# Query projection: per-head sums of squares formed from tile pairs added on the vector engine

A Trainium2 kernel in raw Bass, reviewed for correctness before it was run.

## The reference

~~~python
import jax, jax.numpy as jnp
from jax import lax
import numpy as np
D_MODEL = 1024
BATCH = 1
SEQ = 1024
DEPTH = 1
DEC_BATCH = 8
DEC_SEQ = 16
PAST_LEN = 128
CHUNK = 64
EPS = 1e-6
NEG_INF = -1e30
GDN_HEADS = 4
GDN_DK = 128
GDN_DV = 128
GDN_CONV = 4
GDN_QK = GDN_HEADS * GDN_DK
GDN_V = GDN_HEADS * GDN_DV
GDN_CONV_CH = 2 * GDN_QK + GDN_V
SWA_HEADS = 4
SWA_KV_HEADS = 2
SWA_GROUP = SWA_HEADS // SWA_KV_HEADS
SWA_HD = 64
WINDOW = 128
WIN_CHUNKS = WINDOW // CHUNK
SWA_Q = SWA_HEADS * SWA_HD
SWA_KV = SWA_KV_HEADS * SWA_HD
SC_WIDTH = 256
SC_CONV = 3
MEM_TOKENS = 256
MEM_HEADS = 4
MEM_HD = D_MODEL // MEM_HEADS
D_FF = 2816
FFN_CONV = 3
IN_SIZES = (GDN_CONV_CH, GDN_V, GDN_HEADS, GDN_HEADS, SWA_Q, SWA_KV, SWA_KV, SC_WIDTH, SC_WIDTH, SC_WIDTH)
D_IN = GDN_CONV_CH + GDN_V + 2 * GDN_HEADS + SWA_Q + 2 * SWA_KV + 3 * SC_WIDTH
MIX_WIDTH = GDN_V + SWA_Q + SC_WIDTH
kernel_name = "hymba_gdn_swa_shortconv_streaming_step"
def rmsnorm(x, g):
    xf = x.astype(jnp.float32)
    y = xf * lax.rsqrt(jnp.mean(xf * xf, axis=-1, keepdims=True) + EPS)
    return (y * g.astype(jnp.float32)).astype(x.dtype)
def l2norm(x):
    xf = x.astype(jnp.float32)
    return (xf * lax.rsqrt(jnp.sum(xf * xf, axis=-1, keepdims=True) + EPS)).astype(x.dtype)
def split_cols(a, sizes):
    out, o = [], 0
    for s in sizes:
        out.append(a[..., o:o + s])
        o += s
    return out
def causal_dwconv(x, buf, w):
    W = w.shape[0]
    T = x.shape[1]
    xp = jnp.concatenate([buf.astype(x.dtype), x], axis=1)
    y = xp[:, 0:T] * w[0]
    for i in range(1, W):
        y = y + xp[:, i:i + T] * w[i]
    return y, xp[:, T:]
def gated_delta(q, k, v, g, beta, S0):
    B, T, H, dk = q.shape
    dv = v.shape[-1]
    C = CHUNK if T % CHUNK == 0 else T
    N = T // C
    def blk(a):
        a = a.reshape((B, N, C, H) + a.shape[3:])
        return jnp.moveaxis(a, (1, 3), (0, 2))
    qf, kf, vf = (blk(a).astype(jnp.float32) for a in (q, k, v))
    gc = jnp.cumsum(blk(g).astype(jnp.float32), axis=-1)
    bt = blk(beta).astype(jnp.float32)
    idx = jnp.arange(C)
    strict = idx[:, None] > idx[None, :]
    incl = idx[:, None] >= idx[None, :]
    diff = gc[..., :, None] - gc[..., None, :]
    dec_strict = jnp.exp(jnp.where(strict, diff, NEG_INF))
    dec_incl = jnp.exp(jnp.where(incl, diff, NEG_INF))
    kk = jnp.einsum('nbhid,nbhjd->nbhij', kf, kf)
    lower = bt[..., :, None] * kk * dec_strict + jnp.eye(C, dtype=jnp.float32)
    rhs = jnp.concatenate([bt[..., None] * vf, (bt * jnp.exp(gc))[..., None] * kf], axis=-1)
    sol = lax.linalg.triangular_solve(lower, rhs, left_side=True, lower=True, unit_diagonal=True)
    u0, wk = sol[..., :dv], sol[..., dv:]
    qk = jnp.einsum('nbhid,nbhjd->nbhij', qf, kf) * dec_incl
    qg = qf * jnp.exp(gc)[..., None]
    kd = kf * jnp.exp(gc[..., -1:] - gc)[..., None]
    gl = jnp.exp(gc[..., -1])
    def step(S, xs):
        u0c, wc, qkc, qgc, kdc, glc = xs
        u = u0c - jnp.einsum('bhck,bhkv->bhcv', wc, S)
        o = jnp.einsum('bhck,bhkv->bhcv', qgc, S) + jnp.einsum('bhij,bhjv->bhiv', qkc, u)
        S = glc[..., None, None] * S + jnp.einsum('bhck,bhcv->bhkv', kdc, u)
        return S, o
    S, o = lax.scan(step, S0.astype(jnp.float32), (u0, wk, qk, qg, kd, gl))
    o = jnp.moveaxis(o, (0, 2), (1, 3)).reshape(B, T, H, dv)
    return o, S
def sink_probs(s, sinks):
    sk = sinks.astype(jnp.float32).reshape(SWA_KV_HEADS, SWA_GROUP)[:, :, None, None]
    m = jnp.maximum(jnp.max(s, axis=-1, keepdims=True), sk)
    p = jnp.exp(s - m)
    return p / (jnp.sum(p, axis=-1, keepdims=True) + jnp.exp(sk - m))
def swa_prompt(q, k, v, sinks):
    B, T = q.shape[:2]
    N = T // CHUNK
    qb = q.reshape(B, N, CHUNK, SWA_KV_HEADS, SWA_GROUP, SWA_HD)
    def band(a):
        ab = a.reshape(B, N, CHUNK, SWA_KV_HEADS, SWA_HD)
        ap = jnp.pad(ab, ((0, 0), (WIN_CHUNKS, 0), (0, 0), (0, 0), (0, 0)))
        return jnp.concatenate([ap[:, i:i + N] for i in range(WIN_CHUNKS + 1)], axis=2)
    kb, vb = band(k), band(v)
    key_chunk = jnp.arange(N)[:, None] + jnp.arange(WIN_CHUNKS + 1)[None, :] - WIN_CHUNKS
    valid = jnp.repeat(key_chunk >= 0, CHUNK, axis=1)
    s = jnp.einsum('bnqhgd,bnkhd->bnhgqk', qb, kb, preferred_element_type=jnp.float32) * (SWA_HD ** -0.5)
    s = jnp.where(valid[None, :, None, None, None, :], s, NEG_INF)
    p = sink_probs(s, sinks).astype(v.dtype)
    o = jnp.einsum('bnhgqk,bnkhd->bnqhgd', p, vb)
    return o.reshape(B, T, SWA_Q)
def swa_sample(q, k, v, k_past, v_past, sinks):
    B, T = q.shape[:2]
    qg = q.reshape(B, T, SWA_KV_HEADS, SWA_GROUP, SWA_HD)
    kk = jnp.concatenate([k_past.astype(k.dtype), k], axis=1)
    vv = jnp.concatenate([v_past.astype(v.dtype), v], axis=1)
    s = jnp.einsum('bqhgd,bkhd->bhgqk', qg, kk, preferred_element_type=jnp.float32) * (SWA_HD ** -0.5)
    p = sink_probs(s, sinks).astype(v.dtype)
    o = jnp.einsum('bhgqk,bkhd->bqhgd', p, vv)
    return o.reshape(B, T, SWA_Q)
def memory_kv(mem, lw):
    B, M, _ = mem.shape
    m = rmsnorm(mem, lw['mem_in_norm_g'])
    k = rmsnorm((m @ lw['w_mk']).reshape(B, M, MEM_HEADS, MEM_HD), lw['mem_k_norm_g'])
    v = (m @ lw['w_mv']).reshape(B, M, MEM_HEADS, MEM_HD)
    return k, v
def memory_attend(hn, mem_k, mem_v, lw):
    B, T, _ = hn.shape
    q = rmsnorm((hn @ lw['w_mq']).reshape(B, T, MEM_HEADS, MEM_HD), lw['mem_q_norm_g'])
    s = jnp.einsum('bqhd,bkhd->bhqk', q, mem_k.astype(q.dtype), preferred_element_type=jnp.float32) * (MEM_HD ** -0.5)
    p = jax.nn.softmax(s, axis=-1).astype(hn.dtype)
    o = jnp.einsum('bhqk,bkhd->bqhd', p, mem_v.astype(hn.dtype)).reshape(B, T, D_MODEL)
    return o @ lw['w_mo']
def trunk_layer(x, mem_k, mem_v, gdn_S0, gdn_buf, sc_buf, ffn_buf, swa_k_past, swa_v_past, lw):
    B, T, _ = x.shape
    xn = rmsnorm(x, lw['norm_mix_g'])
    (qkv_raw, z, a, b, sq, sk, sv, sc_b, sc_c, sc_h) = split_cols(xn @ lw['w_in'], IN_SIZES)
    qkv, gdn_buf_new = causal_dwconv(qkv_raw, gdn_buf, lw['w_gdn_conv'])
    qkv = jax.nn.silu(qkv)
    gq, gk, gv = split_cols(qkv, (GDN_QK, GDN_QK, GDN_V))
    gq = l2norm(gq.reshape(B, T, GDN_HEADS, GDN_DK)) * (GDN_DK ** -0.5)
    gk = l2norm(gk.reshape(B, T, GDN_HEADS, GDN_DK))
    gv = gv.reshape(B, T, GDN_HEADS, GDN_DV)
    log_decay = -jnp.exp(lw['gdn_a_log'].astype(jnp.float32)) * jax.nn.softplus(
        a.astype(jnp.float32) + lw['gdn_dt_bias'].astype(jnp.float32))
    beta = jax.nn.sigmoid(b.astype(jnp.float32))
    go, S = gated_delta(gq, gk, gv, log_decay, beta, gdn_S0)
    go = rmsnorm(go, lw['gdn_norm_g']) * jax.nn.silu(z.astype(jnp.float32).reshape(B, T, GDN_HEADS, GDN_DV))
    out_a = go.reshape(B, T, GDN_V).astype(x.dtype)
    sq = rmsnorm(sq.reshape(B, T, SWA_HEADS, SWA_HD), lw['swa_q_norm_g'])
    sk = rmsnorm(sk.reshape(B, T, SWA_KV_HEADS, SWA_HD), lw['swa_k_norm_g'])
    sv = sv.reshape(B, T, SWA_KV_HEADS, SWA_HD)
    if swa_k_past is None:
        out_b = swa_prompt(sq, sk, sv, lw['swa_sinks'])
    else:
        out_b = swa_sample(sq, sk, sv, swa_k_past, swa_v_past, lw['swa_sinks'])
    cu, sc_buf_new = causal_dwconv(sc_c * sc_h, sc_buf, lw['w_sc_conv'])
    out_c = sc_b * cu
    h = x + jnp.concatenate([out_a, out_b, out_c], axis=-1) @ lw['w_o']
    h = h + memory_attend(rmsnorm(h, lw['norm_mem_g']), mem_k, mem_v, lw)
    u, ffn_buf_new = causal_dwconv(rmsnorm(h, lw['norm_ffn_g']) @ lw['w_up'], ffn_buf, lw['w_ffn_conv'])
    ug, uv = split_cols(u, (D_FF, D_FF))
    h = h + (jax.nn.silu(ug) * uv) @ lw['w_down']
    return h, S.astype(x.dtype), gdn_buf_new, sc_buf_new, ffn_buf_new, sk, sv
def setup_inputs(seed: int = 0) -> dict:
    key = jax.random.key(seed)
    ks = iter(jax.random.split(key, 48))
    def nrm(shape, scale=1.0):
        return jax.random.normal(next(ks), shape, jnp.float32) * scale
    def dense(shape):
        return nrm(shape, shape[-2] ** -0.5)
    def gain(shape):
        return 1.0 + nrm(shape, 0.02)
    swa_buf = min(WINDOW, PAST_LEN)
    dt = jnp.exp(jax.random.uniform(next(ks), (DEPTH, GDN_HEADS), jnp.float32, np.log(1e-3), np.log(1e-1)))
    inputs = {
        'x_prompt': nrm((BATCH, SEQ, D_MODEL)),
        'x_sample': nrm((DEC_BATCH, DEC_SEQ, D_MODEL)),
        'mem_prompt': nrm((BATCH, MEM_TOKENS, D_MODEL)),
        'state_gdn': nrm((DEPTH, DEC_BATCH, GDN_HEADS, GDN_DK, GDN_DV), 0.1),
        'state_gdn_conv': nrm((DEPTH, DEC_BATCH, GDN_CONV - 1, GDN_CONV_CH)),
        'cache_swa_k': nrm((DEPTH, DEC_BATCH, swa_buf, SWA_KV_HEADS, SWA_HD)),
        'cache_swa_v': nrm((DEPTH, DEC_BATCH, swa_buf, SWA_KV_HEADS, SWA_HD)),
        'state_sc_conv': nrm((DEPTH, DEC_BATCH, SC_CONV - 1, SC_WIDTH)),
        'cache_mem_k': nrm((DEPTH, DEC_BATCH, MEM_TOKENS, MEM_HEADS, MEM_HD)),
        'cache_mem_v': nrm((DEPTH, DEC_BATCH, MEM_TOKENS, MEM_HEADS, MEM_HD)),
        'state_ffn_conv': nrm((DEPTH, DEC_BATCH, FFN_CONV - 1, 2 * D_FF)),
        'norm_mix_g': gain((DEPTH, D_MODEL)),
        'w_in': dense((DEPTH, D_MODEL, D_IN)),
        'w_gdn_conv': nrm((DEPTH, GDN_CONV, GDN_CONV_CH), GDN_CONV ** -0.5),
        'gdn_a_log': jnp.log(jax.random.uniform(next(ks), (DEPTH, GDN_HEADS), jnp.float32, 1.0, 16.0)),
        'gdn_dt_bias': dt + jnp.log(-jnp.expm1(-dt)),
        'gdn_norm_g': gain((DEPTH, GDN_DV)),
        'swa_q_norm_g': gain((DEPTH, SWA_HD)),
        'swa_k_norm_g': gain((DEPTH, SWA_HD)),
        'swa_sinks': nrm((DEPTH, SWA_HEADS), 0.5),
        'w_sc_conv': nrm((DEPTH, SC_CONV, SC_WIDTH), SC_CONV ** -0.5),
        'w_o': dense((DEPTH, MIX_WIDTH, D_MODEL)),
        'norm_mem_g': gain((DEPTH, D_MODEL)),
        'mem_in_norm_g': gain((DEPTH, D_MODEL)),
        'w_mq': dense((DEPTH, D_MODEL, D_MODEL)),
        'w_mk': dense((DEPTH, D_MODEL, D_MODEL)),
        'w_mv': dense((DEPTH, D_MODEL, D_MODEL)),
        'mem_q_norm_g': gain((DEPTH, MEM_HD)),
        'mem_k_norm_g': gain((DEPTH, MEM_HD)),
        'w_mo': dense((DEPTH, D_MODEL, D_MODEL)),
        'norm_ffn_g': gain((DEPTH, D_MODEL)),
        'w_up': dense((DEPTH, D_MODEL, 2 * D_FF)),
        'w_ffn_conv': nrm((DEPTH, FFN_CONV, 2 * D_FF), FFN_CONV ** -0.5),
        'w_down': dense((DEPTH, D_FF, D_MODEL)),
    }
    return inputs
def reference(x_prompt, x_sample, mem_prompt,
              state_gdn, state_gdn_conv, cache_swa_k, cache_swa_v, state_sc_conv,
              cache_mem_k, cache_mem_v, state_ffn_conv,
              norm_mix_g, w_in, w_gdn_conv, gdn_a_log, gdn_dt_bias, gdn_norm_g,
              swa_q_norm_g, swa_k_norm_g, swa_sinks, w_sc_conv, w_o,
              norm_mem_g, mem_in_norm_g, w_mq, w_mk, w_mv, mem_q_norm_g, mem_k_norm_g, w_mo,
              norm_ffn_g, w_up, w_ffn_conv, w_down):
    hp, hs = x_prompt, x_sample
    Bp, Tp, _ = x_prompt.shape
    keep = min(WINDOW, Tp)
    p_S, p_gb, p_sk, p_sv, p_sb, p_mk, p_mv, p_fb = [], [], [], [], [], [], [], []
    s_S, s_gb, s_sk, s_sv, s_sb, s_fb = [], [], [], [], [], []
    for l in range(DEPTH):
        lw = {
            'norm_mix_g': norm_mix_g[l], 'w_in': w_in[l], 'w_gdn_conv': w_gdn_conv[l],
            'gdn_a_log': gdn_a_log[l], 'gdn_dt_bias': gdn_dt_bias[l], 'gdn_norm_g': gdn_norm_g[l],
            'swa_q_norm_g': swa_q_norm_g[l], 'swa_k_norm_g': swa_k_norm_g[l], 'swa_sinks': swa_sinks[l],
            'w_sc_conv': w_sc_conv[l], 'w_o': w_o[l], 'norm_mem_g': norm_mem_g[l],
            'mem_in_norm_g': mem_in_norm_g[l], 'w_mq': w_mq[l], 'w_mk': w_mk[l], 'w_mv': w_mv[l],
            'mem_q_norm_g': mem_q_norm_g[l], 'mem_k_norm_g': mem_k_norm_g[l], 'w_mo': w_mo[l],
            'norm_ffn_g': norm_ffn_g[l], 'w_up': w_up[l], 'w_ffn_conv': w_ffn_conv[l], 'w_down': w_down[l],
        }
        mk, mv = memory_kv(mem_prompt, lw)
        dt_p = hp.dtype
        hp, S, gb, sb, fb, sk, sv = trunk_layer(
            hp, mk, mv,
            jnp.zeros((Bp, GDN_HEADS, GDN_DK, GDN_DV), dt_p),
            jnp.zeros((Bp, GDN_CONV - 1, GDN_CONV_CH), dt_p),
            jnp.zeros((Bp, SC_CONV - 1, SC_WIDTH), dt_p),
            jnp.zeros((Bp, FFN_CONV - 1, 2 * D_FF), dt_p),
            None, None, lw)
        p_S.append(S); p_gb.append(gb); p_sb.append(sb); p_fb.append(fb)
        p_sk.append(sk[:, Tp - keep:]); p_sv.append(sv[:, Tp - keep:])
        p_mk.append(mk); p_mv.append(mv)
        hs, S, gb, sb, fb, sk, sv = trunk_layer(
            hs, cache_mem_k[l], cache_mem_v[l], state_gdn[l], state_gdn_conv[l],
            state_sc_conv[l], state_ffn_conv[l], cache_swa_k[l], cache_swa_v[l], lw)
        s_S.append(S); s_gb.append(gb); s_sb.append(sb); s_fb.append(fb)
        s_sk.append(sk); s_sv.append(sv)
    y_prompt, y_sample = hp, hs
    p_state_gdn = jnp.stack(p_S)
    p_state_gdn_conv = jnp.stack(p_gb)
    p_cache_swa_k = jnp.stack(p_sk)
    p_cache_swa_v = jnp.stack(p_sv)
    p_state_sc_conv = jnp.stack(p_sb)
    p_cache_mem_k = jnp.stack(p_mk)
    p_cache_mem_v = jnp.stack(p_mv)
    p_state_ffn_conv = jnp.stack(p_fb)
    s_state_gdn = jnp.stack(s_S)
    s_state_gdn_conv = jnp.stack(s_gb)
    s_swa_k_new = jnp.stack(s_sk)
    s_swa_v_new = jnp.stack(s_sv)
    s_state_sc_conv = jnp.stack(s_sb)
    s_state_ffn_conv = jnp.stack(s_fb)
    return (y_prompt, y_sample,
            p_state_gdn, p_state_gdn_conv, p_cache_swa_k, p_cache_swa_v, p_state_sc_conv,
            p_cache_mem_k, p_cache_mem_v, p_state_ffn_conv,
            s_state_gdn, s_state_gdn_conv, s_swa_k_new, s_swa_v_new, s_state_sc_conv, s_state_ffn_conv)
_drawn_inputs = setup_inputs
def setup_inputs(seed=0):
    import zlib
    import numpy as np
    out = dict(_drawn_inputs(seed))
    spreads = {}
    factors = {'gdn_norm_g': 5.068,
     'swa_q_norm_g': 8.0,
     'swa_k_norm_g': 2.791,
     'swa_sinks': 64.0,
     'norm_mem_g': 8.0,
     'mem_in_norm_g': 2.904,
     'mem_q_norm_g': 8.0,
     'mem_k_norm_g': 2.764,
     'norm_ffn_g': 2.805}
    for name, (base, spread) in spreads.items():
        noise = np.random.default_rng([zlib.crc32(name.encode()), seed]).standard_normal(out[name].shape)
        drawn = base * np.exp(spread * noise) if base else spread * noise
        out[name] = __import__('jax').numpy.asarray(drawn.astype(out[name].dtype))
    for name, factor in factors.items():
        out[name] = (out[name] * factor).astype(out[name].dtype)
    return out
~~~

## The kernel before

This version passed the check below.

Parts that the change does not touch are left out, as marked.

~~~python
from contextlib import ExitStack
import concourse.bass as bass
from concourse import mybir
F32 = mybir.dt.float32
F32R = mybir.dt.float32r
ALU = mybir.AluOpType
ACT = mybir.ActivationFunctionType
AX = mybir.AxisListType
P = 128
D = 1024
KD = D // P
TP = 1024
NB, TB = 8, 16
TS = NB * TB
T = TP + TS
NT = T // P
PT = TP // P
NP = 3
TC = T // NP
PP = TP - 2 * TC
HEADS = 4
HW = HEADS * P
CONV_CH = 1536
WIDTH = 3336
EPS = 1e-6
NEG = -1e30
FF = 2816
NF = FF // P
MEM = 256
SWA_HD = 64
V_MIX, V_MEM, V_MIN, V_FFN, V_MQ, V_GN, V_SQ, V_SK, V_GC, V_SC, V_FC = 0, 8, 16, 24, 32, 34, 35, 36, 37, 85, 91
V_ALL = V_FC + 3 * 2 * NF
# ... lines 33 to 46 left out
class Ctx:
    def __init__(self, nc, stack):
        self.nc, self.stack = nc, stack
    def sb(self, name, shape, dt=F32, side="left"):
        return self.stack.enter_context(self.nc.sbuf_tensor(name, shape, dt, side=side))
    def psum(self, name, shape, dt=F32):
        return self.stack.enter_context(self.nc.psum_tensor(name, shape, dt))
    def sem(self, name):
        return self.stack.enter_context(self.nc.semaphore(name))
# ... lines 56 to 83 left out
def stepper(pool, sem):
# ... lines 85 to 90 left out
    return step
def same_block(nc, step, out, ones, k):
    s = 1 << k
    v = out.rearrange("p (b c) -> p b c", c=s)
# ... lines 95 to 120 left out
class NormParts:
    GROUP, RING = 3, 4
    def __init__(self, nc, C, ph, tag, src, sums, gain_col, hi, lo, xn, banks):
        self.nc, self.C, self.src, self.sums, self.gain_col = nc, C, src, sums, gain_col
        self.hi, self.lo, self.banks = hi, lo, banks
# ... lines 126 to 129 left out
    def factors(self):
        self.nc.scalar.activation(self.root[:], self.sums[:], ACT.Sqrt, scale=1.0 / D, bias=self.C.eps[:, 0:1]
                                  ).then_inc(self.rooted, 1)
    def inverse(self, dve):
        dve.wait_ge(self.rooted, 1)
        self.nc.vector.reciprocal(self.inv[:], self.root[:]).then_inc(self.inverted, 1)
        dve.wait_ge(self.inverted, 1)
    def scale(self, dve, g):
        if g >= 2:
# ... lines 139 to 184 left out
class InputNorm(NormParts):
    SPREAD = {0: 3, 1: 4, 2: 5, 8: 6, 9: 7, 10: 8}
    def __init__(self, nc, C, ph, src, hi, lo, xn, banks, squares, landed, ready):
        super().__init__(nc, C, ph, "nx", src, C.h_sums, V_MIX, hi, lo, xn, banks)
        self.squares, self.landed, self.ready = squares, landed, ready
        self.summed, self.vec_copied = ph.sem("nx_summed"), ph.sem("nx_vec_copied")
    def square(self, act, t):
        act.wait_ge(self.landed[t], 16)
        if t:
            act.wait_ge(self.summed, t)
        self.nc.scalar.activation(self.squares, self.src[:, t, :], ACT.Square, accum_out=self.sums[:, t:t + 1]
                                  ).then_inc(self.summed, 1)
    def lengths(self, act, g):
        ts = slice(g * self.GROUP, (g + 1) * self.GROUP)
        act.wait_ge(self.summed, (g + 1) * self.GROUP)
        self.nc.scalar.activation(self.root[:, ts], self.sums[:, ts], ACT.Sqrt, scale=1.0 / D, bias=self.C.eps[:, 0:1]
                                  ).then_inc(self.rooted, 1)
    def scale(self, dve, g):
        ts = slice(g * self.GROUP, (g + 1) * self.GROUP)
        dve.wait_ge(self.rooted, g + 1)
        self.nc.vector.reciprocal(self.inv[:, ts], self.root[:, ts]).then_inc(self.inverted, 1)
        dve.wait_ge(self.inverted, g + 1)
        super().scale(dve, g)
    def on_scalar(self, act):
# ... lines 209 to 230 left out
class FeatureWeights:
    RING = 2
# ... lines 233 to 248 left out
    def high_first(self, nc, act, n):
        self.wait(act, n)
        nc.scalar.activation(self.hi[:, n], self.raw[:, n], ACT.Copy).then_inc(self.high, 1)
    def low_parts(self, nc, pool, n_tiles):
        for n in range(n_tiles):
            pool.wait_ge(self.high, n + 1)
# ... lines 255 to 280 left out
SPILL = {**{("z", h): h for h in range(HEADS)}, ("swa_q", 0): 4, ("swa_q", 1): 5, ("swa_k", 0): 6, ("swa_v", 0): 7,
         ("sc_b", 0): 8, ("sc_b", 1): 9}
B32 = 32
E_ALL = NT
GROUPS = ((PT, NT), (0, 4), (4, PT))
ROOM = 6736
KK_AT = {(0, 2): (0, 1), (1, 1): (2, 3), (1, 2): (4,), (2, 0): (5,), (2, 1): (6, 7), (2, 2): (8,)}
# ... lines 288 to 339 left out
def in_projection(nc, C, A, O, M, hi, lo, weights, spill, scratch, x_tiles):
    tiles = column_tiles()
    n_tiles = len(tiles)
    RING = weights.RING
# ... lines 344 to 349 left out
    FIRST = convs[0][0]
    COVER = convs[-1][0] + 1
    L4, L3 = xp_len(4), xp_len(3)
    with C.phase() as ph:
        w_hi, w_lo, high, split = weights.hi, weights.lo, weights.high, weights.split
        R = M["blocks"]
# ... lines 356 to 455 left out
        def _(pe):
# ... lines 457 to 484 left out
            def turn_state(m):
                W = 3 if m < 2 else 4
# ... lines 487 to 509 left out
            def sum_squares(r):
                pe.wait_ge(squared, r + 1)
                if r:
                    pe.wait_ge(logged, r)
                for p in range(NP):
                    ins = nc.tensor.matmul(sums[:, p, 0:TC], C.ones[:], R.squares[:, p * TC:p * TC + TC], start=True, stop=True)
                ins.then_inc(summed, 1)
            def kk(e):
                pe.wait_ge(normed, HEADS)
# ... lines 519 to 560 left out
            for n, (kind, i, cols) in enumerate(tiles):
                rows = sum(c for _, c in cols)
                pe.wait_ge(split, n + 1)
                for piece in range(NP):
# ... lines 565 to 569 left out
                    for k in range(KD):
                        if n == 0:
                            norm.before_product(pe, piece, k)
                        for m, (w, x) in enumerate(((w_hi, hi), (w_hi, lo), (w_lo, hi))):
                            ins = nc.tensor.matmul(banks[0:rows, piece, 0:TC], w[:, n % 2, k, 0:rows],
                                                   x[:, k, piece * TC:piece * TC + TC], start=(k == 0 and m == 0),
                                                   stop=(k == KD - 1 and m == 2))
                    ins.then_inc(projected, 1)
                    beside(n, piece)
        def pieces(n):
            return [(p, p * TC, TC if p < 2 else PP) for p in range(NP)]
        @block.scalar
        def _(act):
            def weights_high(n):
                rows = sum(c for _, c in tiles[n][2])
                weights.wait(act, n)
                if n >= 2:
                    act.wait_ge(projected, NP * (n - 1))
                if n == 2:
                    act.wait_ge(split, 2)
# ... lines 590 to 601 left out
            def square(r):
                act.wait_ge(silu_done, r + 1)
                if r:
                    act.wait_ge(summed, r)
                nc.scalar.activation(R.squares, row(r), ACT.Square).then_inc(squared, 1)
            def root(r):
                act.wait_ge(summed, r + 1)
                if r >= 2:
                    act.wait_ge(normed, r - 1)
# ... lines 611 to 613 left out
                act.wait_ge(logged, r + 1)
                nc.scalar.activation(to, to, ACT.Exp, scale=-0.5).then_inc(rooted, 1)
            def gates_first():
                act.wait_ge(dve_step, 1)
# ... lines 618 to 622 left out
                act.wait_ge(act_step, 2)
                nc.scalar.activation(l_ab, e_ab, ACT.Ln, bias=C.ones[:, 0:1]).then_inc(act_step, 1)
            def gates_last():
                act.wait_ge(gc_ready, 2)
# ... lines 627 to 664 left out
            for n, (kind, i, cols) in enumerate(tiles):
                rows = sum(c for _, c in cols)
                if by_act[n]:
                    for p, (bank, c0, cn) in enumerate(pieces(n)):
                        act.wait_ge(projected, NP * n + p + 1)
                        if kind == "conv":
                            pad = padded_of[kind, i]
# ... lines 672 to 704 left out
        def _(pool):
            def store_state(m):
                W = 3 if m < 2 else 4
# ... lines 708 to 730 left out
            for pad in range(14):
                W = 3 if pad < 2 else 4
# ... lines 733 to 750 left out
                if pad == 9:
                    pool.wait_ge(pairs_landed, 32)
                    for g_ in range(3):
                        diff(g_)
            pool.wait_ge(summed, 2 * HEADS)
            pool.wait_ge(gc_stored, 32)
            for g_ in range(3):
# ... lines 758 to 763 left out
        def _(dve):
# ... lines 765 to 771 left out
            def taps(W, pad, vec0, stride):
                nonlocal steps
                L = xp_len(W) - (W - 1)
# ... lines 775 to 787 left out
            def gather_tail(m):
                W = 3 if m < 2 else 4
# ... lines 790 to 794 left out
            def save_state(m):
                W = 3 if m < 2 else 4
# ... lines 797 to 802 left out
            def gates_first():
                dve.wait_ge(gate_turned, 1)
                nc.vector.tensor_tensor(raw, gate_ps[:, :, 0:4], each(C.dt_bias[:], NT), ALU.add).then_inc(dve_step, 1)
                dve.wait_ge(dve_step, 1)
                nc.vector.tensor_scalar(pos, raw, 0.0, None, ALU.max).then_inc(dve_step, 1)
                dve.wait_ge(act_step, 3)
                nc.vector.tensor_scalar(eb, eb, 1.0, None, ALU.add).then_inc(dve_step, 1)
                dve.wait_ge(dve_step, 3)
                nc.vector.reciprocal(beta[:], eb).then_inc(dve_step, 1)
                dve.wait_ge(act_step, 5)
                nc.vector.tensor_tensor(pos, pos, l_ab, ALU.add).then_inc(dve_step, 1)
                dve.wait_ge(dve_step, 5)
                nc.vector.scalar_tensor_tensor(g[:], pos, -1.0, each(rate, NT), ALU.mult, ALU.mult).then_inc(dve_step, 1)
# ... lines 816 to 825 left out
            def normalize(r):
                dve.wait_ge(rooted, r + 1)
                x = row(r)
                nc.vector.scalar_tensor_tensor(x, x, 1.0 if r < HEADS else float(P) ** -0.5, logs[r % 2], ALU.mult, ALU.mult
# ... lines 830 to 854 left out
            def eliminate(a, b):
                L, Y = square_of(R.tri), square_of(R.sol)
# ... lines 857 to 862 left out
            def eliminate_sample():
                H = TB
# ... lines 865 to 909 left out
            for n, (kind, i, cols) in enumerate(tiles):
# ... lines 911 to 920 left out
                if kind == "sc_h":
                    dve.wait_ge(act_freed, NP * act_tiles[at["sc_c", i]])
                    dve.wait_ge(padded, i + 1)
                    for p, (bank, c0, cn) in enumerate(pieces(n)):
                        dve.wait_ge(projected, NP * n + p + 1)
                        ins = nc.vector.tensor_tensor(xp[:, i, 2 + c0:2 + c0 + cn], banks[:, bank, 0:cn], sc_c[:, c0:c0 + cn],
                                                      ALU.mult)
# ... lines 928 to 935 left out
                elif kind == "sc_b":
                    save_state(i)
                    to = stage_slot(dve, n)
                    for p, (bank, c0, cn) in enumerate(pieces(n)):
                        dve.wait_ge(projected, NP * n + p + 1)
                        ins = nc.vector.tensor_tensor(to[:, c0:c0 + cn], banks[:, bank, 0:cn], y[:, c0:c0 + cn], ALU.mult)
                        if p == 2:
# ... lines 943 to 958 left out
def delta_scan(nc, C, A, O, M, spill, gc_by_head, ahead):
    q, kv, beta, tail, bu, dec = M["q"], M["kv"], M["beta"], M["tail"], M["beta_up"], M["gc_pairs"]
    R = M["blocks"]
    S_TILE = PT
    N = 2 * PT
    with C.phase() as ph:
# ... lines 965 to 1191 left out
        def _(act):
# ... lines 1193 to 1240 left out
            def out_squares(e):
# ... lines 1242 to 1244 left out
                for h in range(HEADS):
                    ins = nc.scalar.activation(on[:, h, :], o[:, e % 2, h, :], ACT.Square, accum_out=ss[:, e % 2, h:h + 1])
                ins.then_inc(squared, 1)
                act.wait_ge(squared, e + 1)
                nc.scalar.activation(root[:, e % 2], ss[:, e % 2], ACT.Ln, scale=1.0 / P, bias=C.eps[:, 0:1]).then_inc(rooted, 1)
                act.wait_ge(rooted, e + 1)
                nc.scalar.activation(inv[:, e % 2], root[:, e % 2], ACT.Exp, scale=-0.5).then_inc(inverted, 1)
            def out_scale(e):
                act.wait_ge(inverted, e + 1)
                for h in range(HEADS):
                    ins = nc.scalar.activation(on[:, h, :], o[:, e % 2, h, :], ACT.Copy, scale=inv[:, e % 2, h:h + 1])
# ... lines 1256 to 1373 left out
        def _(dve):
# ... lines 1375 to 1423 left out
            def new_state(e, c):
                n = 2 * (e - 1) + c
                dve.wait_ge(s_product, n + 1)
                dve.wait_ge(sg_done, n + 1)
                nc.vector.tensor_tensor(S[:], Sg[:], banks[2][:], ALU.add).then_inc(s_done, 1)
            def gate(e):
                dve.wait_ge(o_turned, e + 1)
# ... lines 1431 to 1438 left out
            def sample_state(b):
                dve.wait_ge(sample_product, b + 1)
                dve.wait_ge(sample_decayed, b + 1)
                nc.vector.tensor_tensor(S0[:, b], S0[:, b], banks[7][:], ALU.add).then_inc(sample_done, 1)
            widen(0)
            nc.vector.memset(l5[:], 0.0)
# ... lines 1445 to 1472 left out
def attention(nc, C, tag, scale, hide, sinks, scores, sample_scores, values, dest, loads=None, buffers=None,
# ... lines 1474 to 1476 left out
    with C.phase() as ph:
# ... lines 1478 to 1481 left out
        B = buffers(ph) if buffers else {}
# ... lines 1483 to 1555 left out
        def _(dve):
# ... lines 1557 to 1561 left out
            def maxima(t):
# ... lines 1563 to 1567 left out
                if hide:
# ... lines 1569 to 1571 left out
                    nc.vector.scalar_tensor_tensor(p[:, i], s_bank[:, i], scale, each(C.hide[:, kind, :], HEADS),
                                                   ALU.mult, ALU.add).then_inc(s["hidden"], 1)
                    dve.wait_ge(s["hidden"], t + 1)
                    src = p[:, i]
                nc.vector.tensor_reduce(mx[:, i], src, AX.X, ALU.max).then_inc(s["max_step"], 1)
                dve.wait_ge(s["max_step"], max_steps * t + 1)
                if sinks is not None:
                    nc.vector.tensor_tensor(mx[:, i], mx[:, i], sinks, ALU.max).then_inc(s["max_step"], 1)
                    dve.wait_ge(s["max_step"], max_steps * t + 2)
                    if t >= 2:
                        dve.wait_ge(s["summed"], t - 1)
                    nc.vector.tensor_tensor(es[:, i], sinks, mx[:, i], ALU.subtract).then_inc(s["max_step"], 1)
                if factor is not None:
# ... lines 1585 to 1589 left out
            def denominators(t):
                i = t % 2
                dve.wait_ge(s["exp_done"], act_exps * (t + 1))
                if sinks is not None:
                    nc.vector.tensor_tensor(den[:, i], den[:, i], es[:, i], ALU.add).then_inc(s["maxed"], 1)
                    dve.wait_ge(s["maxed"], t + 1)
                if t >= 2:
                    dve.wait_ge(s["normed"], t - 1)
                nc.vector.reciprocal(rec[:, i], den[:, i]).then_inc(s["summed"], 1)
            maxima(0)
            maxima(1)
# ... lines 1601 to 1623 left out
        def _(act):
# ... lines 1625 to 1633 left out
            def exponentials(t):
                i = t % 2
                act.wait_ge(s["max_step"], max_steps * (t + 1))
                if t >= 2:
                    act.wait_ge(s["turned"], t - 1)
                    act.wait_ge(s["summed"], t - 1)
                src = p if hide else s_bank
                for h in range(HEADS):
# ... lines 1642 to 1659 left out
        def _(pool):
# ... lines 1661 to 1664 left out
            for t in range(NT):
                if direct and t == last:
                    direct["masks"](pool, B, s, 0, None)
                pool.wait_ge(s["summed"], t + 1)
                nc.gpsimd.tensor_tensor(p[:, t % 2], p[:, t % 2], over(rec[:, t % 2], 256), ALU.mult
                                        ).then_inc(s["normed"], 1)
# ... lines 1671 to 1681 left out
PAIRS, PAIR_RING, RAW_RING = 2 * KD, 5, 4
UNITS_FIRST = KD
UNITS_AT = [(4, 4)] * 5 + [(2, 2)] * 3 + [(4, 0)]
ROWS_AT = {0: 1, 1: 2, 2: 3, 3: 4, 4: 5, 6: 6, 8: 7}
PAIRS_FIRST = 4
PAIRS_AT = {0: (4, 5, 6, 7), 1: (8,), 2: (9, 10, 11, 12), 4: (13, 14, 15)}
def window_and_memory(nc, C, A, O, M, ahead):
# ... lines 1689 to 1693 left out
    with C.phase() as ph:
# ... lines 1695 to 1733 left out
        EXPS, STEPS = HEADS + 1, 4
# ... lines 1735 to 1771 left out
        def _(pe):
            unit = 0
            def sum_row(r):
# ... lines 1775 to 1782 left out
                for piece in range(NP):
                    ins = nc.tensor.matmul(row_bank(r)[:, piece, 0:TC], C.pair_ones[:],
                                           squares[:, r, TC * piece:TC * piece + TC], start=True, stop=True)
                ins.then_inc(summed, 1)
            def turn_memory(n):
                bank = (o_bank, m_bank)[n % 2]
# ... lines 1789 to 1913 left out
        def _(dve):
            def square(r):
                nc.vector.tensor_tensor(squares[:, r, :], rows[r][0], rows[r][0], ALU.mult).then_inc(squared_dve, 1)
            def normalize(r):
                dve.wait_ge(rooted, r + 1)
                x, gain = rows[r]
                nc.vector.scalar_tensor_tensor(x, x, C.vec[:, gain:gain + 1], logs[:, r, :], ALU.mult, ALU.mult
# ... lines 1921 to 1931 left out
            def maxima(i):
# ... lines 1933 to 1944 left out
                if i >= 2:
                    dve.wait_ge(inverted, i - 1)
                nc.vector.tensor_tensor(es[:, b], C.sinks[:], mx[:, b], ALU.subtract).then_inc(max_step, 1)
                nc.vector.tensor_scalar(nm[:, b], mx[:, b], -1.0, None, ALU.mult).then_inc(max_step, 1)
            def denominators(i):
                b = i % 2
                dve.wait_ge(exp_done, EXPS * (i + 1))
                nc.vector.tensor_tensor(den[:, b], den[:, b], es[:, b], ALU.add).then_inc(den_step, 1)
                dve.wait_ge(den_step, i + 1)
                if i >= 2:
                    dve.wait_ge(p_normed, i - 1)
                nc.vector.reciprocal(rec[:, b], den[:, b]).then_inc(inverted, 1)
            def output_copy(i):
                t = tile_at[i]
                dve.wait_ge(valued, i + 1)
                nc.vector.tensor_copy(C.mixT[:, 4:6, P * t:P * t + P], o_bank[:, 0:2, :]).then_inc(out_copied, 1)
            def normalize_keys():
                dve.wait_ge(k_rooted, 1)
                nc.vector.tensor_scalar(k_mean[:], k_sums[:], 1.0 / 256, EPS, ALU.mult, ALU.add).then_inc(k_refined, 1)
                nc.vector.tensor_tensor(k_step[:], k_inv[:], k_inv[:], ALU.mult).then_inc(k_refined, 1)
                dve.wait_ge(k_refined, 2)
                nc.vector.scalar_tensor_tensor(k_step[:], k_mean[:], -0.5, k_step[:], ALU.mult, ALU.mult).then_inc(k_refined, 1)
                dve.wait_ge(k_refined, 3)
                nc.vector.scalar_tensor_tensor(k_inv[:], k_step[:], 1.5, k_inv[:], ALU.add, ALU.mult).then_inc(k_refined, 1)
                dve.wait_ge(k_refined, 4)
                for n in range(2 * HEADS):
# ... lines 1971 to 2018 left out
        def _(act):
            def root(r):
                act.wait_ge(summed, r + 1)
                nc.scalar.activation(logs[:, r, :].rearrange("p (n c) -> p n c", n=NP), row_bank(r)[:, :, 0:TC], ACT.Ln,
                                     scale=1.0 / SWA_HD, bias=C.eps[:, 0:1]).then_inc(logged, 1)
                act.wait_ge(logged, r + 1)
                nc.scalar.activation(logs[:, r, :], logs[:, r, :], ACT.Exp, scale=-0.5).then_inc(rooted, 1)
            def high(f):
                n, j = divmod(f, 2)
# ... lines 2028 to 2099 left out
        def _(pool):
# ... lines 2101 to 2104 left out
            pool.wait_ge(C.spill_landed, 48)
            nc.gpsimd.tensor_tensor(squares[:, 1, :], sq[:, 0], sq[:, 0], ALU.mult).then_inc(squared_pool, 1)
            pool.wait_ge(m_squared, 2)
            nc.gpsimd.memset(masked_flat, 0.0).then_inc(cleared, 1)
# ... lines 2109 to 2118 left out
            for i in range(NT):
                b = i % 2
                pool.wait_ge(inverted, i + 1)
                nc.gpsimd.tensor_tensor(p[:, b], p[:, b], over(rec[:, b], 256), ALU.mult).then_inc(p_normed, 1)
                for j in PAIRS_AT.get(i, ()):
                    if j % 2 == 0:
                        weights_low(j)
class RowWeights:
    RING = 3
# ... lines 2128 to 2142 left out
    def wait(self, engine, i):
        engine.wait_ge(self.landed[i % self.RING], 16 * (i // self.RING + 1))
def row_projection(nc, C, tag, actT, n_tiles, weights, out, sums, residual=None, loaded=False, squares=None, stored=None,
                   stored_too=None):
    A_RING, together = 4, 3
    with C.phase() as ph:
# ... lines 2149 to 2155 left out
        act_high, act_split_first, act_split_later, w_high, w_split, projected, freed = (
            ph.sem(f"{tag}_{n}") for n in ("act_high", "act_split_first", "act_split_later", "w_high", "w_split",
                                           "projected", "freed"))
        block = ph.block()
        def act_tile(t):
            return actT[:, :, P * t:P * t + P]
        @block.sync
        def _(sp):
            if not loaded:
                weights.load_first(sp)
            weights.load_rest(sp, w_split)
            for t, rows in enumerate(residual or ()):
                sp.dma_start(out[:, t, :], rows).then_inc(r_landed[t], 16)
            if stored_too:
                sp.wait_ge(stored_too, 32)
        @block.tensor
        def _(pe):
            def products(n, k):
# ... lines 2174 to 2176 left out
                for i, (a, w) in enumerate(passes):
                    ins = nc.tensor.matmul(banks[:, n % 8, :], a[:, t % A_RING, k, :], w[:, k, col],
                                           start=(k == 0 and i == 0), stop=(k == KD - 1 and i == 2))
                if k == KD - 1:
                    ins.then_inc(projected, 1)
            for k in range(KD):
                pe.wait_ge(w_split, k + 1)
                for n in range(2 * together):
                    if k == 0 and n % 2 == 0:
                        pe.wait_ge(act_split_first, n // 2 + 1)
                    products(n, k)
            for n in range(2 * together, 2 * n_tiles):
                if n % 2 == 0:
                    pe.wait_ge(act_split_later, n // 2 - together + 1)
                if n >= 8:
                    pe.wait_ge(freed, n - 7)
                for k in range(KD):
                    products(n, k)
        @block.scalar
        def _(act):
            def act_hi_part(t):
                if t >= A_RING:
                    act.wait_ge(projected, 2 * (t - A_RING + 1))
                nc.scalar.activation(a_hi[:, t % A_RING], act_tile(t), ACT.Copy).then_inc(act_high, 1)
            act_hi_part(0)
# ... lines 2202 to 2206 left out
            def sum_of_squares(t):
                act.wait_ge(freed, 2 * t + 2)
                if t:
                    act.wait_ge(summed, t)
                elif stored:
                    act.wait_ge(stored, 16)
                nc.scalar.activation(squares, out[:, t, :], ACT.Square, accum_out=sums[:, t:t + 1]).then_inc(summed, 1)
            for t in range(together, n_tiles):
                act_hi_part(t)
                if t >= A_RING:
                    sum_of_squares(t - A_RING)
            for t in range(n_tiles - A_RING, n_tiles):
                sum_of_squares(t)
        @block.gpsimd
        def _(pool):
            for k in range(KD):
                pool.wait_ge(w_high, k + 1)
                nc.gpsimd.tensor_tensor(w_lo[:, k], weights.at(k), w_hi[:, k].bitcast(F32), ALU.subtract
                                        ).then_inc(w_split, 1)
            for t in range(together, n_tiles):
                pool.wait_ge(act_high, t + 1)
                nc.gpsimd.tensor_tensor(a_lo[:, t % A_RING], act_tile(t), a_hi[:, t % A_RING].bitcast(F32), ALU.subtract
                                        ).then_inc(act_split_later, 1)
        @block.vector
        def _(dve):
            for t in range(together):
                dve.wait_ge(act_high, t + 1)
                nc.vector.tensor_tensor(a_lo[:, t], act_tile(t), a_hi[:, t].bitcast(F32), ALU.subtract
                                        ).then_inc(act_split_first, 1)
            for n in range(2 * n_tiles):
                t, half = divmod(n, 2)
                to = out[:, t, 512 * half:512 * half + 512]
                if residual and half == 0:
                    dve.wait_ge(r_landed[t], 16)
                dve.wait_ge(projected, n + 1)
                nc.vector.tensor_tensor(to, to, banks[:, n % 8, :], ALU.add).then_inc(freed, 1)
def query_projection(nc, C, tag, src, src_sums, gain_col, hi, lo, weights, n_tiles, out, inv_norm, beside):
    RING = weights.RING
    with C.phase() as ph:
        w_hi, w_lo, high, split = weights.hi, weights.lo, weights.high, weights.split
        banks = ph.psum(f"{tag}_banks", [P, 2 * NP, 512])
        squares = ph.sb(f"{tag}_squares", [P, 2, T])
        root = ph.sb(f"{tag}_root", [P, NT, HEADS])
        sums = ph.psum(f"{tag}_sums", [P, NT, HEADS])
        more = ph.psum(f"{tag}_more", [P, 512])
        norm = NormParts(nc, C, ph, f"{tag}_norm", src, src_sums, gain_col, hi, lo,
                         out[:].rearrange("p k t -> p (k t)")[:, KD * T - 6 * D:KD * T],
                         [banks[:, NP + p, :] for p in range(NP)] + [more[:]])
        projected, freed, squared, summed, rooted, inverted = (ph.sem(f"{tag}_{n}") for n in (
            "projected", "freed", "squared", "summed", "rooted", "inverted"))
        block = ph.block()
        @block.sync
        def _(sp):
            weights.load_first(sp)
            for n in range(RING, n_tiles):
                sp.wait_ge(split, n - RING + 1)
                weights.load(sp, n)
            beside(sp)
        @block.gpsimd
        def _(pool):
            weights.low_parts(nc, pool, n_tiles)
        @block.tensor
        def _(pe):
            def sum_squares(n):
                pe.wait_ge(squared, n + 1)
                for t in range(NT):
                    ins = nc.tensor.matmul(sums[:, t, n // 2:n // 2 + 1], squares[:, n % 2, P * t:P * t + P], C.ones[:, 0:1],
                                           start=(n + t == 0), stop=(n % 2 == 1), skip_group_check=True)
                ins.then_inc(summed, 1)
            norm.first_third(pe)
            for n in range(n_tiles):
                pe.wait_ge(split, n + 1)
                if n >= 2:
                    pe.wait_ge(freed, n - 1)
                for p in range(NP):
                    for k in range(KD):
                        if n == 0:
                            norm.before_product(pe, p, k)
                        for i, (w, x) in enumerate(((w_hi, hi), (w_hi, lo), (w_lo, hi))):
                            ins = nc.tensor.matmul(banks[:, (n % 2) * NP + p, 0:TC], w[:, n % 2, k, :],
                                                   x[:, k, TC * p:TC * p + TC], start=(k == 0 and i == 0),
                                                   stop=(k == KD - 1 and i == 2))
                    ins.then_inc(projected, 1)
                if n:
                    sum_squares(n - 1)
            sum_squares(n_tiles - 1)
        @block.scalar
        def _(act):
            def weights_high(n):
                weights.wait(act, n)
                if n >= 2:
                    act.wait_ge(projected, NP * (n - 1))
                nc.scalar.activation(w_hi[:, n % 2], weights.raw[:, n % RING], ACT.Copy).then_inc(high, 1)
            norm.factors()
            weights.high_first(nc, act, 0)
            norm.on_scalar(act, lambda: weights.high_first(nc, act, 1))
            for n in range(n_tiles):
                for p in range(NP):
                    act.wait_ge(projected, NP * n + p + 1)
                    ins = nc.scalar.activation(out[:, n, TC * p:TC * p + TC], banks[:, (n % 2) * NP + p, 0:TC], ACT.Copy)
                ins.then_inc(freed, 1)
                if n + 2 < n_tiles:
                    weights_high(n + 2)
            act.wait_ge(summed, n_tiles)
            nc.scalar.activation(root[:], sums[:], ACT.Sqrt, scale=1.0 / 256, bias=C.eps[:, 0:1]).then_inc(rooted, 1)
        @block.vector
        def _(dve):
            norm.on_vector(dve)
            for n in range(n_tiles):
                dve.wait_ge(freed, n + 1)
                if n >= 2:
                    dve.wait_ge(summed, n - 1)
                nc.vector.tensor_tensor(squares[:, n % 2, :], out[:, n, :], out[:, n, :], ALU.mult).then_inc(squared, 1)
            dve.wait_ge(rooted, 1)
            nc.vector.reciprocal(inv_norm[:], root[:]).then_inc(inverted, 1)
            dve.wait_ge(inverted, 1)
def memory_attention(nc, C, A, qT, inv_norm, kT, v, attnT):
    def buffers(ph):
        return {"kb": ph.sb("mem_k_one", [P, 2, 2, D]), "vb": ph.sb("mem_v_one", [P, 2, 2, D]),
                "kbT": ph.sb("mem_k_one_t", [P, 2, 2, MEM]), "masked": ph.sb("mem_masked", [P, 2, 8, P]),
                "masked_ready": ph.sem("mem_masked_ready"), "cleared": ph.sem("mem_cleared"),
                "k_landed": [ph.sem(f"mem_k_landed{i}") for i in range(2)],
                "v_landed": [ph.sem(f"mem_v_landed{i}") for i in range(4)],
                "k_turned": ph.sem("mem_k_turned"), "k_copied": ph.sem("mem_k_copied"),
                "k_used": ph.sem("mem_k_used"), "v_used": ph.sem("mem_v_used")}
    def v_one(B, b):
        return (B["vb"] if b % 4 < 2 else B["kb"])[:, b % 2]
    def loads(sp, B, s):
        def load_k(b):
            if b >= 2:
                sp.wait_ge(B["k_turned"], HEADS * (b - 1))
            sp.dma_start(B["kb"][:, b % 2], A["cache_mem_k"][0, b].rearrange("(t p) h d -> p t (h d)", p=P)
                         ).then_inc(B["k_landed"][b % 2], 16)
        def load_v(b):
            if 2 <= b < 4:
                sp.wait_ge(B["k_turned"], HEADS * (NB - 3 + b))
            if b >= 4:
                sp.wait_ge(B["v_used"], b - 3)
            sp.dma_start(v_one(B, b), A["cache_mem_v"][0, b].rearrange("(t p) h d -> p t (h d)", p=P)
                         ).then_inc(B["v_landed"][b % 4], 16)
        for b in range(2):
            load_k(b)
        for b in range(2):
            load_v(b)
        for b in range(2, NB):
            load_k(b)
        for b in range(2, NB):
            load_v(b)
    def scores(pe, t, out):
        for h in range(HEADS):
            for j in range(2):
                ins = nc.tensor.matmul(out[:, h, :], qT[:, 2 * h + j, P * t:P * t + P], kT[:, 2 * h + j, :],
                                       start=(j == 0), stop=(j == 1))
        return ins
    def clear(pool, B):
        nc.gpsimd.memset(B["masked"][:], 0.0).then_inc(B["cleared"], 1)
        pool.wait_ge(B["cleared"], 1)
    def masks(pool, B, s, first, pT):
        for n in range(first, first + NB):
# ... lines 2366 to 2376 left out
    def sample_scores(pe, B, s, out, o_bank):
        for m in range(HEADS * NB + 2):
            if m >= 2:
# ... lines 2380 to 2382 left out
                for j in range(2):
                    ins = nc.tensor.matmul(out[:, h, :], B["masked"][:, b % 2, 2 * h + j, :], B["kbT"][:, m % 2, j, :],
                                           start=(b == 0 and h % 2 == 0 and j == 0), stop=(b == NB - 1 and j == 1),
                                           skip_group_check=True)
                ins.then_inc(B["k_used"], 1)
            if m < HEADS * NB:
# ... lines 2389 to 2457 left out
def ffn(nc, C, A, O, h, hi, lo, weights):
    W = 3
    L = xp_len(W)
    LY = L - (W - 1)
    NG = 2 * NT
    with C.phase() as ph:
# ... lines 2464 to 2484 left out
        G, V = 0, 1
        LAST = NG * (NF - 1)
# ... lines 2487 to 2671 left out
        def _(dve):
# ... lines 2673 to 2682 left out
            def body(f, now, before, more):
# ... lines 2684 to 2697 left out
                if before:
                    for n in range(NG):
# ... lines 2700 to 2702 left out
                        if before >= 2:
                            dve.wait_ge(added, NG * (f - 2) + n + 1)
                        nc.vector.tensor_tensor(to, to, banks[:, d_bank[n % 5], :], ALU.add).then_inc(added, 1)
            norm.on_vector(dve)
            cycles(dve, body)
def program(nc, A, O):
    with ExitStack() as stack:
        C = Ctx(nc, stack)
# ... lines 2711 to 2722 left out
        C.ffn_old = nc.dram_tensor("ffn_old_kept", (P, 2 * NF, 16), F32, kind="Internal").ap()
        C.ffn_old_stored = C.sem("ffn_old_stored")
        columns = [cols for _, _, cols in column_tiles()]
        spill = nc.dram_tensor("spill", (len(SPILL), P, T), F32, kind="Internal").ap()
        gc_scratch = (nc.dram_tensor("gc_by_head", (HEADS, T), F32, kind="Internal").ap(),
                      nc.dram_tensor("gc_by_chunk", (2, NT * HEADS, 64), F32, kind="Internal").ap())
        mix = ExitStack()
        with ExitStack() as first:
            M = {}
# ... lines 2732 to 2735 left out
            for name, shape in (("upto", [P, 2, P]), ("after", [P, 2, P]), ("block_mask", [P, P]), ("upto_pairs", [P, 2, 64]),
                                ("hide", [P, 3, 256])):
                M[name] = first.enter_context(nc.sbuf_tensor(name, shape, F32))
# ... lines 2739 to 2741 left out
            M["ffn_old"] = keys_values.enter_context(nc.sbuf_tensor("ffn_old", [P, 2 * NF, 16], F32))
            M["kv"] = keys_values.enter_context(nc.sbuf_tensor("kv", [P, 8, T], F32))
            delta = keys_values.enter_context(ExitStack())
            for name in ("g", "beta", "up", "tail", "beta_up", "gc"):
                M[name] = delta.enter_context(nc.sbuf_tensor(f"gate_{name}", [P, NT, HEADS], F32))
            M["blocks"] = Blocks(delta.enter_context(nc.sbuf_tensor("room", [P, ROOM], F32)))
# ... lines 2748 to 2757 left out
            M["mem_k_scratch"] = nc.dram_tensor("mem_k_t_kept", (P, KD, MEM), F32, kind="Internal").ap()
            swa = first.enter_context(nc.sbuf_tensor("swa_rows", [P, 4, T], F32, side="right"))[:]
# ... lines 2760 to 2771 left out
        h = stack.enter_context(nc.sbuf_tensor("h", [P, NT, D], F32))
# ... lines 2773 to 2776 left out
        with ExitStack() as second:
            kT = second.enter_context(nc.sbuf_tensor("mem_k_t", [P, KD, MEM], F32))
            v = second.enter_context(nc.sbuf_tensor("mem_v", [P, 2, D], F32))
            with C.phase() as ph:
# ... lines 2781 to 2787 left out
                qT = second.enter_context(nc.sbuf_tensor("mem_q_t", [P, KD, T], F32))
                inv_norm = second.enter_context(nc.sbuf_tensor("mem_q_inv_norm", [P, NT, HEADS], F32))
                query_projection(nc, C, "mq", h, C.h_sums, V_MEM, hn_hi, hn_lo, weights, KD, qT, inv_norm, load_memory)
            attnT = attn.enter_context(nc.sbuf_tensor("mem_attn_t", [P, KD, T], F32, side="right"))
# ... lines 2792 to 2798 left out
_INS = ["x_prompt", "x_sample", "mem_prompt", "state_gdn", "state_gdn_conv", "cache_swa_k", "cache_swa_v",
# ... lines 2800 to 2803 left out
_OUTS = [("y_prompt", (1, 1024, 1024)), ("y_sample", (8, 16, 1024)), ("p_gdn", (1, 1, 4, 128, 128)),
# ... lines 2805 to 2809 left out
def kernel(**inputs):
# ... lines 2811 to 2816 left out
    for name in _INS:
        a = _np.ascontiguousarray(inputs[name])
        arrays[f"in_{name}"] = a
        A[name] = nc.dram_tensor(f"in_{name}", a.shape, _mybir.dt.from_np(a.dtype), kind="ExternalInput").ap()
    for name, shape in _OUTS:
        O[name] = nc.dram_tensor(f"out_{name}", shape, _mybir.dt.float32, kind="ExternalOutput").ap()
# ... lines 2823 to 2826 left out
~~~

## The change

Each query head spans two feature tiles, and the norm needs the sum of squares over both. For the first three heads the vector engine now adds the two squared tiles, so the tensor engine runs one set of nine column-sum matmuls per head instead of two. The last head keeps its two separate accumulating passes, so that no extra vector add lies on the tail before the final square root. Semaphore `paired` announces each finished pair, and the `summed` thresholds are renumbered to five increments.

~~~diff
--- before.py
+++ after.py
@@ -2251,10 +2251,10 @@
         more = ph.psum(f"{tag}_more", [P, 512])
         norm = NormParts(nc, C, ph, f"{tag}_norm", src, src_sums, gain_col, hi, lo,
                          out[:].rearrange("p k t -> p (k t)")[:, KD * T - 6 * D:KD * T],
                          [banks[:, NP + p, :] for p in range(NP)] + [more[:]])
-        projected, freed, squared, summed, rooted, inverted = (ph.sem(f"{tag}_{n}") for n in (
-            "projected", "freed", "squared", "summed", "rooted", "inverted"))
+        projected, freed, squared, paired, summed, rooted, inverted = (ph.sem(f"{tag}_{n}") for n in (
+            "projected", "freed", "squared", "paired", "summed", "rooted", "inverted"))
         block = ph.block()
         @block.sync
         def _(sp):
             weights.load_first(sp)
@@ -2267,12 +2267,17 @@
             weights.low_parts(nc, pool, n_tiles)
         @block.tensor
         def _(pe):
             def sum_squares(n):
-                pe.wait_ge(squared, n + 1)
+                h = n // 2
+                pair = h < HEADS - 1
+                if pair:
+                    pe.wait_ge(paired, h + 1)
+                else:
+                    pe.wait_ge(squared, n + 1)
                 for t in range(NT):
-                    ins = nc.tensor.matmul(sums[:, t, n // 2:n // 2 + 1], squares[:, n % 2, P * t:P * t + P], C.ones[:, 0:1],
-                                           start=(n + t == 0), stop=(n % 2 == 1), skip_group_check=True)
+                    ins = nc.tensor.matmul(sums[:, t, h:h + 1], squares[:, n % 2, P * t:P * t + P], C.ones[:, 0:1],
+                                           start=(h + t == 0 and pair), stop=(n % 2 == 1), skip_group_check=True)
                 ins.then_inc(summed, 1)
             norm.first_third(pe)
             for n in range(n_tiles):
                 pe.wait_ge(split, n + 1)
@@ -2286,9 +2291,9 @@
                             ins = nc.tensor.matmul(banks[:, (n % 2) * NP + p, 0:TC], w[:, n % 2, k, :],
                                                    x[:, k, TC * p:TC * p + TC], start=(k == 0 and i == 0),
                                                    stop=(k == KD - 1 and i == 2))
                     ins.then_inc(projected, 1)
-                if n:
+                if n and (n % 2 == 0 or n == n_tiles - 1):
                     sum_squares(n - 1)
             sum_squares(n_tiles - 1)
         @block.scalar
         def _(act):
@@ -2306,18 +2311,22 @@
                     ins = nc.scalar.activation(out[:, n, TC * p:TC * p + TC], banks[:, (n % 2) * NP + p, 0:TC], ACT.Copy)
                 ins.then_inc(freed, 1)
                 if n + 2 < n_tiles:
                     weights_high(n + 2)
-            act.wait_ge(summed, n_tiles)
+            act.wait_ge(summed, n_tiles // 2 + 1)
             nc.scalar.activation(root[:], sums[:], ACT.Sqrt, scale=1.0 / 256, bias=C.eps[:, 0:1]).then_inc(rooted, 1)
         @block.vector
         def _(dve):
             norm.on_vector(dve)
             for n in range(n_tiles):
+                h = n // 2
                 dve.wait_ge(freed, n + 1)
                 if n >= 2:
-                    dve.wait_ge(summed, n - 1)
+                    dve.wait_ge(summed, h if n % 2 else h - 1)
                 nc.vector.tensor_tensor(squares[:, n % 2, :], out[:, n, :], out[:, n, :], ALU.mult).then_inc(squared, 1)
+                if n % 2 and h < HEADS - 1:
+                    dve.wait_ge(squared, n + 1)
+                    nc.vector.tensor_tensor(squares[:, 1, :], squares[:, 0, :], squares[:, 1, :], ALU.add).then_inc(paired, 1)
             dve.wait_ge(rooted, 1)
             nc.vector.reciprocal(inv_norm[:], root[:]).then_inc(inverted, 1)
             dve.wait_ge(inverted, 1)
 def memory_attention(nc, C, A, qT, inv_norm, kT, v, attnT):
~~~

## The check

The check is the build for the chip, then a run in the instruction-level simulator with its race detector on. The run must end, and the outputs must be finite and agree with the reference within bounds. The ways it can end:

A. it passes
B. a data race: two accesses to the same memory (SBUF, PSUM or DRAM) that nothing orders, a PSUM bank conflict among them
C. a semaphore race: a wait that different increments can meet, or an increment or clear that is not ordered with a wait and can change what the wait sees
D. deadlock or hang: instructions wait on each other for ever, whether the build finds the cycle, the simulator stops, or the run times out
E. NaN or inf turns up in an output or on the way
F. wrong values: finite, but they differ from the reference by more than the check allows
G. a read of memory that was never written or still holds another tile's data, or an access out of bounds
H. the build refuses the kernel: no space, an operand or instruction that the hardware rules do not allow, or a check of the builder such as low-precision accumulation
I. the chip stops the program with an error

## The review, before the run

Constants: `n_tiles = KD = 8`, `HEADS = 4`, `NT = 9`. Pairs exist for h = 0, 1, 2.

**PE calls and counts.** `if n and (n % 2 == 0 or n == n_tiles - 1)` runs `sum_squares(1)` after n=2, `(3)` after n=4, `(5)` after n=6 and `(6)` after n=7, followed by the closing `(7)`. That makes five increments of `summed`. ACT waits for `n_tiles // 2 + 1` = 5, which is exact. The `paired` waits are 1, 2, 3 against three increments. The `squared` waits for the last head are 7 and 8, out of eight.

**PSUM flags.** The only start is h=0, t=0, issued first in the `sums` bank, and it clears the bank's written-bits. Columns of heads 0 to 2 are written once, onto clear bits, so they overwrite. Head 3 overwrites at n=6 and accumulates at n=7. Start-less first writes under `skip_group_check=True` existed before. ACT reads only after the fifth increment. Safe.

**Deadlock.** DVE at n=3, 5, 7 waits for `summed` 1, 2, 3. These follow the PE projections of n=2, 4, 6 and need only `paired` 1, 2, 3, which DVE has already issued. PE's `freed` waits depend on ACT, which does not wait for these DVE steps. No cycle. The wait for `summed >= 0` at n=2 is vacuous.

**squares[:, 1].** It is written at odd n, rewritten in place by the add, and read by PE. The next odd write waits for `summed >= h`, meaning the previous pair's matmuls are done, and those waited for `paired`. At n=7, `summed >= 3` covers `sum_squares(5)`. The add's own reads are covered by `dve.wait_ge(squared, n + 1)`. Safe.

**squares[:, 0].** This slot deserves the least trust. For heads 0 to 2 its reader is no longer PE but the DVE add `tensor_tensor(squares[:, 1, :], squares[:, 0, :], squares[:, 1, :], ...)`. The very next trip, at even n, writes `squares[:, 0]` again. Its waits are:

- n=2: `freed >= 3`, `summed >= 0`. The add to be ordered signals `paired` 1.
- n=4: `freed >= 5`, `summed >= 1`. This implies only `paired` 1, while the add signals `paired` 2.
- n=6: `freed >= 7`, `summed >= 2`. This implies only `paired` 2, while the add signals `paired` 3.

`freed` does not help. PE runs projection n before `sum_squares(n-1)`, so `freed` n+1 can arrive without any wait on the latest `paired`. DVE never waits for `paired` itself. The old wait `summed >= n - 1` always covered this slot's last reader. The new `h - 1` is one pair short.

Only program order on one engine separates the read from the overwrite. A streaming in-order engine would probably still give the right values, so wrong numbers are unlikely.

The race detector is another matter. The rest of the kernel treats program order as insufficient. `act.wait_ge(summed, t)` guards even rewrites of a throwaway `squares` output by the same ACT engine. `dve.wait_ge(inverted, i - 1)` precedes DVE's rewrite of `es`, which DVE itself read. The Trainium skill's VectorE page also says the drain between DVE ops is not a data-visibility fence, though its measurements concern read-after-write. If the detector requires a completion wait for this reuse too, the first report falls at n=2. `dve.wait_ge(paired, h)` or `summed >= h` at even n would close it. No visible line shows that the detector exempts write-after-read on one engine.

**Other points.** Shapes match at [P, T] fp32. Exact in-place overlap of output and second input is elementwise. Both inputs start at partition 0. Adding squares in fp32 before the column sum is numerically harmless. SBUF and PSUM use are unchanged, with one more semaphore. The `xn` scratch inside `out` stays ordered through the n=0 projections. Every byte of `squares` that is read was written first.

Chances: A 41, B 51, C 2, D 1, E 0.5, F 2, G 0.5, H 1.5, I 0.5.

Forecast: B.

## The result

The version failed with a data race.

~~~text
RaceCondition: Single-core race (core 0)
WRITE(mq_squares) without proper synchronization with prior op READ(mq_squares) which is DVE instruction #661, but this WRITE is only synchronized with DVE instructions through #660.
Prior Instruction I-8741 : DVE TensorTensor wait:S[mq_squared]>=2 out=[dt.float32@mq_squares_set+1152:[[2304, 128], [1, 1152]]] in=[dt.float32@mq_squares_set:[[2304, 128], [1, 1152]], dt.float32@mq_squares_set+1152:[[2304, 128], [1, 1152]]] op=AluOpType.add  update:S[mq_paired]++1
Current Instruction I-8744 : DVE TensorTensor wait:S[mq_summed]>=0 out=[dt.float32@mq_squares_set:[[2304, 128], [1, 1152]]] in=[dt.float32@mem_q_t_set+2304:[[9216, 128], [1, 1152]], dt.float32@mem_q_t_set+2304:[[9216, 128], [1, 1152]]] op=AluOpType.mult  update:S[mq_squared]++1
~~~

## The repair

A later version passed the same check. Against the failing version:

~~~diff
--- before.py
+++ after.py
@@ -2315,19 +2315,22 @@
             act.wait_ge(summed, n_tiles // 2 + 1)
             nc.scalar.activation(root[:], sums[:], ACT.Sqrt, scale=1.0 / 256, bias=C.eps[:, 0:1]).then_inc(rooted, 1)
         @block.vector
         def _(dve):
             norm.on_vector(dve)
             for n in range(n_tiles):
                 h = n // 2
                 dve.wait_ge(freed, n + 1)
                 if n >= 2:
-                    dve.wait_ge(summed, h if n % 2 else h - 1)
+                    if n % 2:
+                        dve.wait_ge(summed, h)
+                    else:
+                        dve.wait_ge(paired, h)
                 nc.vector.tensor_tensor(squares[:, n % 2, :], out[:, n, :], out[:, n, :], ALU.mult).then_inc(squared, 1)
                 if n % 2 and h < HEADS - 1:
                     dve.wait_ge(squared, n + 1)
                     nc.vector.tensor_tensor(squares[:, 1, :], squares[:, 0, :], squares[:, 1, :], ALU.add).then_inc(paired, 1)
             dve.wait_ge(rooted, 1)
             nc.vector.reciprocal(inv_norm[:], root[:]).then_inc(inverted, 1)
             dve.wait_ge(inverted, 1)
 def memory_attention(nc, C, A, qT, inv_norm, kT, v, attnT):
     def buffers(ph):
~~~

## Why

The fault is a buffer reused on one engine with no wait for its last reader. Before the change, the tensor engine was the only reader of `squares[:, 0, :]`, and `dve.wait_ge(summed, n - 1)` covered that read before each reuse. After the change, for heads 0 to 2, the last reader of slot 0 is the vector engine's own add:

`nc.vector.tensor_tensor(squares[:, 1, :], squares[:, 0, :], squares[:, 1, :], ALU.add).then_inc(paired, 1)`

The next even trip overwrites slot 0. The new wait `dve.wait_ge(summed, h if n % 2 else h - 1)` covers at most the matmuls one pair too early, and no wait before that write covers the add.

The message fits trips n=1 and n=2.

- The prior instruction waits for `mq_squared>=2` and updates `mq_paired`. That is `dve.wait_ge(squared, n + 1)` at n=1. It reads both halves of `mq_squares_set`, at offsets 0 and 1152, and T = 1024 + 128 = 1152.
- The current instruction waits for `mq_summed>=0`, which is h - 1 with h = 1, at n=2. Its input starts at 2304 = 2 · 1152, that is `out[:, 2, :]`. It writes offset 0, the slot the add reads.

A wait for zero orders nothing. The other wait, `freed` >= 3, does not help either. It follows the tensor engine's projections for n=2, and the tensor engine first waits for `paired` in `sum_squares(1)`, which comes after those projections. So no chain of semaphores leads from the end of the add to the write.

The tool says that the write is synchronized through DVE #660 while the read is #661. This fits the n=1 multiply being #660, since the vector engine itself waited for `squared` 2. That assignment is inferred from code order.

By the same count, n=4 (`summed` >= 1 implies `paired` 1, needs 2) and n=6 (`summed` >= 2 implies `paired` 2, needs 3) have the same gap. Only the report for n=2 is shown, so these two were not observed.

In the repair the active line is `dve.wait_ge(paired, h)` at even n. It waits for 1, 2 and 3 at n = 2, 4 and 6, and these are exactly the completions of the adds that read slot 0. It cannot block for ever, because each add was issued on the same engine in the trip before. Dropping the `summed` wait on even trips loses nothing: the tensor engine reads slot 0 only in `sum_squares(6)`, and no write to the slot follows that.

The repair adds a true completion order and does not hide the access from the detector. Odd trips still wait for `summed` >= h, now as an `if` branch. That wait protects slot 1 against the tensor engine and had no part in the fault. The `sum_squares` flags, the final wait `n_tiles // 2 + 1` and the `squared` wait before the add are unchanged.

Waiting for `summed` >= h at even n should also order the two, through the tensor engine's matmuls after the add, but would hold the vector engine longer; not run. The evidence does not show whether the overwrite ever changed a value.

## On a chip

Nothing shown settles it. The Trainium skill's VectorE page measures stale same-engine reads after writes when no semaphore lies between, and says that a next operation which is not held starts early. It gives no measurement of one instruction's write after another's read, and here an in-order stream would probably finish its reads first, so harm is possible but not shown.

## The review in hindsight

The review was right. The deciding step was to ask, slot by slot, who now reads last: "For heads 0 to 2 its reader is no longer PE but the DVE add". It then set each even trip's `summed` value against the `paired` value it needed, found n=2 to be the first uncovered reuse, and showed that `freed` cannot carry the order because projection n comes before `sum_squares(n-1)`. The tool named that same add and that same multiply. The first of the two waits it proposed, `dve.wait_ge(paired, h)`, is the one in the repair.

What stayed open was whether the detector accepts program order on one engine for a write after a read. The review leaned on an analogy with code that had passed: `es` is read by the vector engine in `denominators`, and `dve.wait_ge(inverted, i - 1)` stands before its next write. That was close evidence, since it is the same kind of reuse on the same engine. A passing kernel that contains such a wait does not prove that it is required, so leaving 41 for a pass was a fair mark of that uncertainty; there is no real flaw in the argument.

## What to carry to other kernels

When a change moves the last read of a buffer from one engine to another, list again for each slot every reader since its last write, and check that the waits before the next write imply the completion of each. Put the first trip's number into each renumbered wait: a threshold of zero orders nothing. Here the detector asked for a completion wait even though reader and overwriter were successive vector operations on the same engine, so check that this engine too has a wait that implies the reader's completion.
